# A change to a kernel

A Trainium2 kernel in raw Bass. Each change is traced through the code before it is run; then its result is given, and at the end why.

## The inputs

From the reference program:

~~~python
D_MODEL = 1024
BATCH = 1
SEQ = 256
DEPTH = 4
HEAD_DIM = 128
N_HEADS = D_MODEL // HEAD_DIM
N_DIFF_HEADS = D_MODEL // (2 * HEAD_DIM)
D_FF = 2816
ROPE_THETA = 500000.0
ROT_DIM = HEAD_DIM // 4
Q_BLOCK = 128
N_MIXERS = 3
EPS = 1e-6
NEG = -1e30
SB_NEG = -1e4
N_SB = (DEPTH + 2) // 3
N_DIFF = (DEPTH + 1) // 3
N_FOX = DEPTH // 3
kernel_name = "hybrid_sb_diff_fox_macaron"
F32 = jnp.float32
_drawn_inputs = setup_inputs
def setup_inputs(seed: int = 0) -> dict:
    key = jax.random.key(seed)
    ks = jax.random.split(key, 13)
    D, F = D_MODEL, D_FF
    x = jax.random.normal(ks[0], (BATCH, SEQ, D), F32)
    norm_g = 1.0 + 0.02 * jax.random.normal(ks[1], (DEPTH, 3, D), F32)
    final_g = 1.0 + 0.02 * jax.random.normal(ks[2], (D,), F32)
    ffn_w_gate = jax.random.normal(ks[3], (DEPTH, 2, D, F), F32) * D ** -0.5
    ffn_w_up = jax.random.normal(ks[4], (DEPTH, 2, D, F), F32) * D ** -0.5
    ffn_w_down = jax.random.normal(ks[5], (DEPTH, 2, F, D), F32) * F ** -0.5
    w_qkv = jax.random.normal(ks[6], (DEPTH, D, 3 * D), F32) * D ** -0.5
    w_o = jax.random.normal(ks[7], (DEPTH, D, D), F32) * D ** -0.5
    diff_lambda = 0.1 * jax.random.normal(ks[8], (N_DIFF, 4, HEAD_DIM), F32)
    diff_subln_g = 1.0 + 0.02 * jax.random.normal(ks[9], (N_DIFF, 2 * HEAD_DIM), F32)
    fox_w_f = jax.random.normal(ks[10], (N_FOX, D, N_HEADS), F32) * 0.5 * D ** -0.5
    fox_b_f = 2.0 + 0.1 * jax.random.normal(ks[11], (N_FOX, N_HEADS), F32)
    return {"x": x, "norm_g": norm_g, "final_g": final_g,
            "ffn_w_gate": ffn_w_gate, "ffn_w_up": ffn_w_up, "ffn_w_down": ffn_w_down,
            "w_qkv": w_qkv, "w_o": w_o,
            "diff_lambda": diff_lambda, "diff_subln_g": diff_subln_g,
            "fox_w_f": fox_w_f, "fox_b_f": fox_b_f}
def setup_inputs(seed=0):
    import zlib
    import numpy as np
    out = dict(_drawn_inputs(seed))
    spreads = {}
    factors = {'final_g': 7.805, 'diff_subln_g': 14.876, 'fox_b_f': 31.064, 'fox_w_f': 8.0}
    for name, (base, spread) in spreads.items():
        noise = np.random.default_rng([zlib.crc32(name.encode()), seed]).standard_normal(out[name].shape)
        drawn = base * np.exp(spread * noise) if base else spread * noise
        out[name] = __import__('jax').numpy.asarray(drawn.astype(out[name].dtype))
    for name, factor in factors.items():
        out[name] = (out[name] * factor).astype(out[name].dtype)
    return out
~~~

## The kernel

This version passes the check below. Parts that the changes do not touch are left out, as marked.

~~~python
import math
from contextlib import ExitStack
import numpy as np
import concourse.bass as bass
from concourse import mybir
F32 = mybir.dt.float32
F32R = mybir.dt.float32r
ALU = mybir.AluOpType
ACT = mybir.ActivationFunctionType
AX_X = mybir.AxisListType.X
P = 128
D, T, FF, DEPTH = 1024, 256, 2816, 4
HD = 128
DT = D // P
TB = T // P
COLS = 256
CHUNK = DT * COLS
HALF = CHUNK // 2
# ... lines 19 to 22 left out
CHUNKS = DEPTH * (2 * FFN_CHUNKS + ATT_CHUNKS)
NORMS = 3 * DEPTH + 1
V_BANK = 2, 3, 2, 0
APART = 1, 2, 0, 3
BANKS = 4
# ... lines 28 to 33 stand in the diff
SCALE = HD ** -0.5
EPS = 1e-6
NEG = -1e30
TRI = T + P
# ... lines 38 to 48 stand in the diff
FFN_ORDER = ([("top", 0), ("bottom", 0)]
             + [x for u in range(1, UNITS) for x in (("top", u), ("bottom", u), ("down", u - 1))]
             + [("down", UNITS - 1)])
def constants():
    c = np.zeros((P, C_END), np.float32)
    a = np.arange(P)
# ... lines 55 to 59 left out
    strict = np.where(a[:, None] < a[None, :], 0.0, NEG)
    causal = np.where(a[None, :] <= a[:, None], 0.0, NEG)
    for at, mask in ((C_STRICT_T, strict), (C_CAUSAL, causal)):
        c[:, at:at + P] = mask
        c[:, at + 2 * P:at + 3 * P] = mask
# ... lines 65 to 76 stand in the diff
    for layer in range(DEPTH):
        for part in range(3):
            att = part == 1
            out.append((layer, 3 * layer + part, chunk, att, layer if att else ffn))
# ... lines 81 to 83 left out
def trunk(nc, stream, x_in, gains, consts, lam_in, subln_in, wf_in, bf_in, final_in, out):
    with ExitStack() as ctx:
        def sb(name, shape, dt=F32):
            return ctx.enter_context(nc.sbuf_tensor(name, shape, dt))
        def sem(name):
            return ctx.enter_context(nc.semaphore(name))
        raw = sb("raw", [P, RAW, CHUNK])
# ... lines 91 to 99 left out
        q_t = sb("q_t", [P, 2, T])
        k_t = sb("k_t", [P, 2, T])
        w_t = sb("w_t", [P, 2, TRI])
        cst = sb("cst", [P, C_END])
# ... lines 104 to 121 left out
        lam_e = sb("lam_e", [P, 2])
        lam = sb("lam", [P, 2])
# ... lines 124 to 129 stand in the diff
        acc = ctx.enter_context(nc.psum_tensor("acc", [P, 4, 512], F32))
        work = ctx.enter_context(nc.psum_tensor("work", [P, 4, 512], F32))
        raw_loaded = [sem(f"raw_loaded{i}") for i in range(RAW)]
        ident_loaded, const_loaded, gain_loaded = sem("ident_loaded"), sem("const_loaded"), sem("gain_loaded")
# ... lines 134 to 142 left out
        mean_ready, r_col_ready = sem("mean_ready"), sem("r_col_ready")
# ... lines 144 to 146 left out
        h_hi_ready, h_split = sem("h_hi_ready"), sem("h_split")
        down_used = sem("down_used")
# ... lines 149 to 155 stand in the diff
        mix_in = sem("mix_in")
        mixed_psum = sem("mixed_psum")
        logw_ready = sem("logw_ready")
        w_ready = sem("w_ready")
        pv_psum = sem("pv_psum")
        raw_half_loaded, hi_half_ready, lo_half_ready = sem("raw_half_loaded"), sem("hi_half_ready"), sem("lo_half_ready")
        osq_ready, ovar_psum, ovar_ready, or_ready, on_ready = (
# ... lines 163 to 168 stand in the diff
        const_ready, idle_ready = sem("const_ready"), sem("idle_ready")
        dve_step, act_step = sem("dve_step"), sem("act_step")
        acc_early, x_early, r_apart_ready = sem("acc_early"), sem("x_early"), sem("r_apart_ready")
        y_ready, stored = sem("y_ready"), sem("stored")
        last_gained_ready, last_ready = sem("last_gained_ready"), sem("last_ready")
        ones = cst[:, C_ONES:C_ONES + P]
        ident = cst[:, C_IDENT:C_IDENT + P]
        later = cst[:, C_LATER:C_LATER + P]
        cum = cst[:, C_CUM:C_CUM + 2 * P]
        strict_t = cst[:, C_STRICT_T:C_STRICT_T + TRI]
# ... lines 179 to 185 stand in the diff
        attn = work[:, 2:4, 0:TRI]
        last_gained = wide_flat[:, 0:HALF_D]
# ... lines 188 to 192 left out
        both = lambda a: a.unsqueeze(1).broadcast_to([a.shape[0], 2, a.shape[1]])
        flat = lambda a: a.rearrange("p a b -> p (a b)")
        halves = lambda ap: ap.rearrange("p (h t) -> p h t", h=2)
# ... lines 196 to 201 left out
        def turned(bank):
# ... lines 203 to 220 left out
        def slot_free(eng, c, turn=0):
# ... lines 222 to 224 left out
            layer, n, c0, att, no = [p for p in phases() if p[2] <= c][-1]
# ... lines 226 to 234 left out
            elif what == "v":
                eng.wait_ge(v_psum, layer * PAIRS + j // 2 * 2 + 2)
            elif what == "o":
                eng.wait_ge(out_used, layer * (PAIRS - 1) + j + 1)
            else:
                eng.wait_ge(qk_psum, 2 * (layer * PAIRS + j) + (what == "k") + 1)
        block = ctx.enter_context(nc.Block())
        @block.sync
# ... lines 243 to 256 stand in the diff
                sp.wait_ge(lo_ready, c - RAW + 1)
                load(c, c)
            for tile, source in ((cst[:, 0:C_IDENT], consts[:, 0:C_IDENT]), (cst[:, C_LATER:], consts[:, C_LATER:]), (lam_q[:], lam_in), (subln[:], subln_in),
                                 (wf[:], wf_in), (bf[:], bf_in), (final_gain[:], final_in)):
                sp.dma_start(tile, source).then_inc(const_loaded, 16)
            rounds = CHUNKS // RAW - PEELED
            with sp.Fori(0, rounds) as turn:
                for k in range(RAW):
                    sp.wait_ge(lo_ready, turn * RAW + ((PEELED - 1) * RAW + k + 1))
                    load(RAW + k, turn * RAW + (PEELED * RAW + k))
            for c in range((rounds + PEELED) * RAW, CHUNKS):
                sp.wait_ge(lo_ready, c - RAW + 1)
                load(c, c)
            for i, bank in enumerate(banks_of(NORMS - 1)):
                cols = slice(bank // TB * HALF_D, (bank // TB + 1) * HALF_D)
                if i == BANKS - 1:
                    sp.wait_ge(last_ready, 1)
                    sp.dma_start(out[:, bank % TB, cols], last_gained).then_inc(stored, 16)
                else:
                    sp.wait_ge(y_ready, i + 1)
                    sp.dma_start(out[:, bank % TB, cols], x_part(bank)).then_inc(stored, 16)
            sp.wait_ge(stored, 16 * BANKS)
        @block.gpsimd
        def _(pool):
# ... lines 281 to 283 left out
            for n in range(NORMS - 1):
                pool.wait_ge(mean_ready, n + 1)
                nc.gpsimd.tensor_tensor(r_col[:, 0:1], mean[:, 0:1], half_neg[:, 0:1], ALU.pow)
                nc.gpsimd.tensor_tensor(r_col[:, 1:2], mean[:, 1:2], half_neg[:, 1:2], ALU.pow).then_inc(r_col_ready, 1)
                if n == 3 * KINDS.index(DIFF) + 1:
                    pool.wait_ge(ovar_ready, PAIRS)
                    nc.gpsimd.tensor_tensor(r_apart[:, 0:1], mean_apart[:, 0:1], half_neg[:, 0:1], ALU.pow)
                    nc.gpsimd.tensor_tensor(r_apart[:, 1:2], mean_apart[:, 1:2], half_neg[:, 1:2],
                                            ALU.pow).then_inc(r_apart_ready, 1)
            for tb in range(TB):
                pool.wait_ge(mean_ready, NORMS + tb)
                nc.gpsimd.tensor_tensor(r_col[:, tb:tb + 1], mean[:, tb:tb + 1], half_neg[:, tb:tb + 1],
                                        ALU.pow).then_inc(r_col_ready, 1)
        @block.scalar
        def _(act):
# ... lines 299 to 303 left out
            def hi(c, turn=0):
                act.wait_ge(raw_loaded[c % RAW], 16 * (c // RAW + 1) + turn * (16 * RING // RAW))
                slot_free(act, c, turn)
                nc.scalar.activation(w_hi[:, c % RING, :], raw[:, c % RAW, :], ACT.Copy).then_inc(hi_ready, 1)
            def first_hi(half):
                if half == 0:
                    act.wait_ge(raw_half_loaded, 16)
                    nc.scalar.activation(w_hi[:, 0, 0:HALF], raw[:, 0, 0:HALF], ACT.Copy).then_inc(hi_half_ready, 1)
                else:
                    act.wait_ge(raw_loaded[0], 16)
                    nc.scalar.activation(w_hi[:, 0, HALF:], raw[:, 0, HALF:], ACT.Copy).then_inc(hi_ready, 1)
                    split[0] = 1
            def split_to(c):
                while split[0] <= min(c, CHUNKS - 1):
                    hi(split[0])
                    split[0] += 1
            def ffn(layer, n, c0, _, f):
                split_to(c0 + (4 if n else 3))
                def hidden_hi(u, turn):
                    act.wait_ge(h_psum, u + 1 + turn * 2)
                    nc.scalar.activation(m_hi[:, u % 2 * 2:u % 2 * 2 + 2, :], halves(unit_bank(u, 0)),
                                         ACT.Copy).then_inc(h_hi_ready, 1)
                def step(s, c, turn):
# ... lines 327 to 336 left out
                    if s == 0:
                        act.wait_ge(r_col_ready, n + 1)
# ... lines 339 to 351 left out
            def attention(layer, n, c0, _, kind):
                first = layer * PAIRS
                kind = KINDS[layer]
                def values(j):
                    split_to(c0 + ATT_ORDER.index(("v", j)) + 3)
                    act.wait_ge(v_psum, first + j + 1)
                    if j == 0:
                        act.wait_ge(r_col_ready, n + 1)
                    half, tb = j // TB, j % TB
                    nc.scalar.activation(v[:, tb, half * HALF_D:(half + 1) * HALF_D], work[:, V_BANK[j], :],
                                         ACT.Identity, scale=r_col[:, tb:tb + 1]).then_inc(v_ready, 1)
                act.preload_act_table_set("natural_log_exp_and_others")
                values(0)
                values(1)
# ... lines 366 to 371 stand in the diff
                    own_step()
                    nc.scalar.activation(fg[:, 1], fg[:, 1], ACT.Exp, scale=-1.0).then_inc(act_step, 1)
# ... lines 374 to 377 left out
                def weights(b):
                    if kind == STICK:
                        act.wait_ge(logw_ready, KINDS[:layer].count(STICK) * PAIRS + b - first + 1)
                        nc.scalar.activation(w_t[:], s_b, ACT.Exp).then_inc(w_ready, 1)
                    else:
                        maps = 1 if kind == DIFF else 2
                        act.wait_ge(mixed_psum, b + 1)
                        nc.scalar.activation(w_t[:, 0:maps], attn[:, 0:maps], ACT.Copy).then_inc(w_ready, 1)
                def mix(b):
                    act.wait_ge(pv_psum, b + 1)
                    slot = 2 * (b % 2)
                    if kind != DIFF:
                        nc.scalar.activation(m_hi[:, slot:slot + 2, :], halves(work[:, 0, :]),
                                             ACT.Copy).then_inc(mix_hi_ready, 1)
                        return
                    if b == first + PAIRS - 1:
# ... lines 394 to 398 left out
                        nc.scalar.activation(scratch[:, 2, 0:2 * T], work[:, 0, :], ACT.Square).then_inc(osq_ready, 1)
                        return
                    nc.scalar.activation(head_out, work[:, 0, :], ACT.Copy)
                    nc.scalar.activation(scratch[:, 2, 0:2 * T], work[:, 0, :], ACT.Square).then_inc(osq_ready, 1)
# ... lines 403 to 454 left out
            def gained_hi(n, bank):
                act.wait_ge(turned_ready, BANKS * n + bank + 1)
                nc.scalar.activation(xg_part(xg_hi, bank), turned_gained(bank), ACT.Copy).then_inc(xg_hi_ready, 1)
            def next_input(n):
# ... lines 459 to 477 left out
                else:
                    for i in range(BANKS):
                        square_sum(n, i)
                    act.wait_ge(last_gained_ready, 1)
# ... lines 482 to 487 stand in the diff
            for phase in phases():
                (attention if phase[3] else ffn)(*phase)
                next_input(phase[1] + 1)
        @block.vector
        def _(dve):
            split = [0]
            own = [0]
            def done(ins):
                own[0] += 1
                ins.then_inc(dve_step, 1)
                dve.wait_ge(dve_step, own[0])
            def lo(c, turn=0):
                dve.wait_ge(hi_ready, c + 1 + turn * RING)
                nc.vector.tensor_tensor(w_lo[:, c % RING, :], raw[:, c % RAW, :], w_hi[:, c % RING, :].bitcast(F32),
                                        ALU.subtract).then_inc(lo_ready, 1)
            def first_lo(half):
                if half == 0:
                    dve.wait_ge(hi_half_ready, 1)
                    nc.vector.tensor_tensor(w_lo[:, 0, 0:HALF], raw[:, 0, 0:HALF], w_hi[:, 0, 0:HALF].bitcast(F32),
                                            ALU.subtract).then_inc(lo_half_ready, 1)
                else:
                    dve.wait_ge(hi_ready, 1)
                    nc.vector.tensor_tensor(w_lo[:, 0, HALF:], raw[:, 0, HALF:], w_hi[:, 0, HALF:].bitcast(F32),
                                            ALU.subtract).then_inc(lo_ready, 1)
                    split[0] = 1
            def split_to(c):
                while split[0] <= min(c, CHUNKS - 1):
                    lo(split[0])
                    split[0] += 1
# ... lines 517 to 520 left out
            def norm_diag(n):
                dve.wait_ge(r_col_ready, n + 1)
                for tb in range(TB):
                    ins = nc.vector.tensor_scalar(r_diag[:, tb * P:(tb + 1) * P], ident, r_col[:, tb:tb + 1], None,
                                                  ALU.mult)
                ins.then_inc(r_diag_ready, 1)
            def norm_row(n):
                dve.wait_ge(r_row_psum, n // 3 + 1)
                nc.vector.tensor_copy(r_row[:], acc[:, 1, 0:T]).then_inc(r_row_ready, 1)
# ... lines 530 to 536 stand in the diff
                                            m_hi[:, u % 2 * 2:u % 2 * 2 + 2, :].bitcast(F32),
                                            ALU.subtract).then_inc(h_split, 1)
                def step(s, c, turn):
# ... lines 540 to 549 left out
                    if s == 0:
                        dve.wait_ge(r_col_ready, n + 1)
                    for tb in range(TB):
                        dve.wait_ge(silu_ready, u * TB + tb + 1 + turn * 4)
# ... lines 554 to 559 stand in the diff
                        body(turn)
                    split[0] = c0 + 3 * (UNITS - 2) - 1 + RING
                hidden_lo(f * UNITS + UNITS - 1, 0)
                split_to(c0 + FFN_CHUNKS + 1)
            def attention(layer, n, c0, _, kind):
                kind = KINDS[layer]
                first = layer * PAIRS
                if layer == 0:
                    dve.wait_ge(const_loaded, 16 * 7)
                split_to(c0 + 2)
                norm_mean(n)
                norm_diag(n)
                split_to(c0 + 3)
                norm_row(n)
                split_to(c0 + 4)
# ... lines 575 to 580 stand in the diff
                    done(nc.vector.tensor_tensor(lam[:, 0:1], lam_e[:, 0:1], lam_e[:, 1:2], ALU.subtract))
                    done(nc.vector.tensor_scalar(lam[:, 1:2], lam[:, 0:1], LAM_INIT, None, ALU.add))
                if kind == FOX:
# ... lines 584 to 590 left out
                    nc.vector.scalar_tensor_tensor(out=flat(fg[:, 3]), in0=flat(fg[:, 0]), scalar=0.0,
                                                   in1=flat(fg[:, 2]), op0=ALU.min,
                                                   op1=ALU.subtract).then_inc(logf_ready, 1)
# ... lines 594 to 602 left out
                def forget_bias():
                    for pair in range(PAIRS):
                        dve.wait_ge(bias_psum, pair + 1)
                        for h in range(2):
                            bank = work[:, 1 if pair % 2 else 3, h * T:(h + 1) * T]
                            head = 2 * pair + h
                            nc.vector.tensor_tensor(wide[:, head, 0:P], causal[:, 0:P], bank[:, 0:P], ALU.subtract)
                            ins = nc.vector.tensor_tensor(wide[:, head, P:TRI], causal[:, P:TRI], bank, ALU.subtract)
                        ins.then_inc(bias_ready, 1)
                    dve.wait_ge(bias_ready, PAIRS)
                def scale_qk(dst, bank, count, scale):
                    dve.wait_ge(qk_psum, count)
# ... lines 615 to 625 stand in the diff
                    nc.vector.tensor_tensor(s_b, s_a, attn, ALU.subtract).then_inc(logw_ready, 1)
                def mix(b):
                    slot = 2 * (b % 2)
                    dve.wait_ge(mix_hi_ready, b + 1)
                    nc.vector.tensor_tensor(m_lo[:, slot:slot + 2, :], halves(work[:, 0, :]),
                                            m_hi[:, slot:slot + 2, :].bitcast(F32),
                                            ALU.subtract).then_inc(mix_ready, 1)
# ... lines 633 to 636 left out
                def sub_norm(b):
                    dve.wait_ge(or_ready, b - first + 1)
                    nc.vector.tensor_tensor(halves(head_out), halves(head_out), both(scratch[:, 2, 0:T]),
                                            ALU.mult).then_inc(on_ready, 1)
# ... lines 641 to 662 left out
                def early_update(i):
                    if i < BANKS - 1:
                        dve.wait_ge(acc_early, i + 1)
                    else:
                        dve.wait_ge(out_used, (layer + 1) * (PAIRS - 1))
                    nc.vector.tensor_tensor(x_part(i), acc[:, i, :], x_part(i), ALU.add).then_inc(x_early, 1)
                def mask(a):
                    j = a - first
                    dve.wait_ge(scores_psum, a + 1)
                    if kind == STICK:
                        nc.vector.tensor_tensor(s_a, attn, both(strict_t), ALU.add).then_inc(scores_ready, 1)
# ... lines 674 to 686 left out
                    nc.vector.tensor_scalar(neg_max[:], row_max[:], -1.0, None, ALU.mult).then_inc(scores_ready, 1)
# ... lines 688 to 710 left out
                for j in range(PAIRS + 1):
                    a, b = first + j, first + j - 1
                    if j < PAIRS:
                        q_chunk = c0 + ATT_ORDER.index(("q", j))
                        if kind != DIFF or j == 0:
                            split_to(q_chunk + 3)
                        if not (kind == DIFF and j == 2):
                            scale_qk(q_t, 0, 2 * a + 1, SCALE)
                        split_to(q_chunk + 3)
# ... lines 720 to 726 stand in the diff
                            split_to(q_chunk + 4)
                    if kind == STICK and j in (2, 4):
                        log_weights(b)
                    if j < PAIRS:
                        scale_qk(k_t, 1, 2 * a + 2, 1.0)
# ... lines 732 to 738 stand in the diff
                        mix(b)
                    if j == PAIRS and kind == DIFF:
                        early_update(0)
                        early_update(1)
                        apart_split(b)
# ... lines 744 to 749 stand in the diff
                            split_to(q_chunk + (5 if j == 1 else 4))
                        sub_norm(b)
                        if j == 2:
                            split_to(q_chunk + 5)
# ... lines 754 to 766 left out
            def update(n, i, scale):
                bank = banks_of(n)[i]
                dve.wait_ge(acc_ready, BANKS * (n - 1) + i + 1)
                if n == 3 * KINDS.index(DIFF) + 2:
                    dve.wait_ge(r_apart_ready, 1)
                    dve.wait_ge(x_early, i + 1)
                    nc.vector.scalar_tensor_tensor(out=x_part(bank), in0=work[:, APART[i], :],
                                                   scalar=r_apart[:, bank % TB:bank % TB + 1], in1=x_part(bank),
                                                   op0=ALU.mult, op1=ALU.add).then_inc(x_updated, 1)
                    return
                nc.vector.scalar_tensor_tensor(out=x_part(bank), in0=acc[:, bank, :], scalar=scale, in1=x_part(bank),
                                               op0=ALU.mult, op1=ALU.add).then_inc(x_updated, 1)
            def gained(n, bank):
                by_row = gain[:, n, bank // TB * FIRST_KS:(bank // TB + 1) * FIRST_KS]
                dve.wait_ge(turned_psum, BANKS * n + bank + 1)
                nc.vector.tensor_tensor(turned_gained(bank), turned(bank),
                                        by_row.unsqueeze(2).broadcast_to([P, FIRST_KS, P]),
                                        ALU.mult).then_inc(turned_ready, 1)
            def gained_lo(n, bank):
                dve.wait_ge(xg_hi_ready, BANKS * n + bank + 1)
                nc.vector.tensor_tensor(xg_part(xg_lo, bank), turned_gained(bank), xg_part(xg_hi, bank).bitcast(F32),
                                        ALU.subtract).then_inc(xg_ready, 1)
# ... lines 789 to 829 left out
            def final_output(tb, half):
                dve.wait_ge(r_col_ready, NORMS + tb)
                part = x_part(TB * half + tb)
                nc.vector.scalar_tensor_tensor(out=part, in0=part, scalar=r_col[:, tb:tb + 1],
                                               in1=final_gain[:, half * HALF_D:(half + 1) * HALF_D],
                                               op0=ALU.mult, op1=ALU.mult).then_inc(y_ready, 1)
            def final_gained():
                dve.wait_ge(x_updated, BANKS * (NORMS - 1))
                nc.vector.tensor_tensor(last_gained, x_part(3), final_gain[:, HALF_D:], ALU.mult).then_inc(last_gained_ready, 1)
# ... lines 839 to 844 left out
        def _(pe):
            def product(dst, a_hi, a_lo, b_hi, b_lo, start, stop, skip=False):
# ... lines 847 to 856 stand in the diff
            def contract_bank(c, slot, bank, first, last, dst=None):
                dst = acc[:, bank, :] if dst is None else dst
                tokens = slice(bank % TB * P, (bank % TB + 1) * P)
                cols = slice(bank // TB * HALF_D, (bank // TB + 1) * HALF_D)
                for t in range(2):
                    ins = product(dst, m_hi[:, slot + t, tokens], m_lo[:, slot + t, tokens],
# ... lines 863 to 882 left out
            def norm_row(n):
                pe.wait_ge(r_diag_ready, n // 3 + 1)
                nc.tensor.matmul(acc[:, 1, 0:T], ones, r_diag[:], start=True, stop=True).then_inc(r_row_psum, 1)
            def ffn(layer, n, c0, _, f):
                def gate_up(u, tb, c, ks):
                    tokens = slice(tb * P, (tb + 1) * P)
# ... lines 889 to 898 left out
                def gate_up_rest(u, tb, c, ks):
                    tokens = slice(tb * P, (tb + 1) * P)
# ... lines 901 to 906 left out
                def very_first_step(u):
# ... lines 908 to 910 left out
                    pe.wait_ge(ident_loaded, 16)
# ... lines 912 to 992 left out
            def attention(layer, n, c0, _, kind):
                kind = KINDS[layer]
                first = layer * PAIRS
                if layer == 0:
                    pe.wait_ge(const_loaded, 16 * 7)
                def values(js):
                    half = js[0] // 2
                    for part in range(2):
                        c = c0 + ATT_ORDER.index(("v", 2 * half + part))
                        pe.wait_ge(lo_ready, c + 1)
                        for j in js:
                            tokens = slice(j % TB * P, (j % TB + 1) * P)
                            if half == 0:
                                pe.wait_ge(xg_ready, BANKS * n + TB * part + j + 1)
                            for k in range(part * FIRST_KS, (part + 1) * FIRST_KS):
                                ins = product(work[:, V_BANK[j], :], xg_hi[:, k, tokens], xg_lo[:, k, tokens],
                                              wide_chunk(w_hi, c)[:, k % FIRST_KS, :],
                                              wide_chunk(w_lo, c)[:, k % FIRST_KS, :], start=k == 0, stop=k == DT - 1)
                            if part:
                                ins.then_inc(v_psum, 1)
                            elif j == 0:
                                turn_part(n, 3)
                def lambda_sums():
# ... lines 1016 to 1037 stand in the diff
                    nc.tensor.matmul(work[:, 3, 8:16], ones, fg[:, 3, 0, :], start=True, stop=False)
                    nc.tensor.matmul(work[:, 3, 8:16], cum[:, 0:P], fg[:, 3, 1, :], start=False,
                                     stop=True).then_inc(cum_psum, 1)
                def forget_bias(pairs):
                    pe.wait_ge(lf_wide_ready, 1)
                    for pair in pairs:
                        if pair == 1:
                            pe.wait_ge(qk_ready, 2 * first + 2)
# ... lines 1046 to 1053 left out
                def scores(a):
                    pe.wait_ge(qk_ready, 2 * a + 2)
# ... lines 1056 to 1066 left out
                def mixed(b):
                    pe.wait_ge(mix_in, b + 1)
                    for h in range(1 if kind == DIFF else 2):
                        bank = work[:, 2 + h, :]
                        if kind == STICK:
                            nc.tensor.matmul(bank[:, 0:TRI], later, s_c[:, h, :], start=True, stop=True)
                            ins = nc.tensor.matmul(bank[:, P:T], ones, s_c[:, h, T:TRI], start=False, stop=True,
                                                   skip_group_check=True)
                        else:
                            for at in range(0, TRI, P):
                                ins = nc.tensor.transpose(bank[:, at:at + P], s_a[:, h, at:at + P], ident)
                    ins.then_inc(mixed_psum, 1)
                def weighted_values(b):
                    pe.wait_ge(w_ready, b + 1)
                    for h in range(2):
                        bank, cols = work[:, 0, h * T:(h + 1) * T], slice((2 * (b - first) + h) * HD, (2 * (b - first) + h + 1) * HD)
                        w = w_t[:, 0 if kind == DIFF else h, :]
                        nc.tensor.matmul(bank, v[:, 0, cols], w[:, 0:T], start=True, stop=True)
                        ins = nc.tensor.matmul(bank[:, P:T], v[:, 1, cols], w[:, T:TRI], start=False, stop=True,
                                               skip_group_check=True)
                    ins.then_inc(pv_psum, 1)
                def output_squares(j):
                    pe.wait_ge(osq_ready, j)
                    nc.tensor.matmul(work[:, 3, 0:T], ones, scratch[:, 2, 0:T], start=True, stop=False)
                    nc.tensor.matmul(work[:, 3, 0:T], ones, scratch[:, 2, T:2 * T], start=False,
                                     stop=True).then_inc(ovar_psum, 1)
                def output(j, banks=(0, 1, 2, 3)):
                    c, b = c0 + ATT_ORDER.index(("o", j)), first + j
                    if banks[0] == 0:
                        pe.wait_ge(lo_ready, c + 1)
                        pe.wait_ge(mix_ready, b + 1)
                    if j == PAIRS - 1:
                        contract_last(c, 2 * (b % 2), n + 1)
                        return
                    if kind == DIFF and j == PAIRS - 2:
                        for bank in banks:
                            ins = contract_bank(c, 2 * (b % 2), bank, False, True)
                            ins.then_inc(acc_early if bank < BANKS - 1 else out_used, 1)
                        return
                    ins = contract_pair(c, 2 * (b % 2), j == 0, banks)
                    if banks[-1] == 3:
                        ins.then_inc(out_used, 1)
                def apart_squares():
                    pe.wait_ge(osq_ready, PAIRS)
                    for tb in range(TB):
                        for h in range(2):
                            at = h * T + tb * P
# ... lines 1114 to 1116 left out
                def output_apart():
# ... lines 1118 to 1121 left out
                    for i in range(BANKS):
                        if i == BANKS - 1:
                            pe.wait_ge(ovar_ready, PAIRS)
                        contract_bank(c, 2 * (b % 2), i, True, True, work[:, APART[i], :]).then_inc(acc_ready, 1)
# ... lines 1126 to 1129 left out
                for j in range(PAIRS):
# ... lines 1131 to 1134 left out
                    if j >= 2:
                        pe.wait_ge(osq_ready, j - 1) if kind == DIFF else pe.wait_ge(mix_ready, b)
# ... lines 1137 to 1143 left out
                    head_projection(c, 0, 1)
                    if kind == FOX and j == 1:
                        pe.wait_ge(bias_ready, PAIRS)
                    head_projection(c + 1, 1, 0)
                    if j == 0 and kind == FOX:
# ... lines 1149 to 1163 stand in the diff
                        values((3,))
                        if kind == FOX:
                            forget_bias((2, 3))
                            pe.wait_ge(bias_ready, 3)
                        if layer == 0:
                            pe.wait_ge(lam_exp, 1)
                        pe.wait_ge(v_ready, first + 3)
                        scores(a)
# ... lines 1172 to 1187 stand in the diff
                before, between = ((), (0, 1)) if kind == STICK else ((0, 1), (2,)) if kind == DIFF else ((0,), (1,))
                if before:
                    output(PAIRS - 2, before)
                mixed(last)
                output(PAIRS - 2, between)
# ... lines 1193 to 1201 left out
def kernel(x, norm_g, final_g, ffn_w_gate, ffn_w_up, ffn_w_down, w_qkv, w_o,
# ... lines 1203 to 1207 left out
    stream = np.empty((CHUNKS, P, CHUNK), np.float32)
# ... lines 1209 to 1211 left out
    half = lambda i: slice(i * HALF_D, (i + 1) * HALF_D)
    quarter = lambda w, i: wide_rows(w[half(i % 2), half(i // 2)])
    both = lambda a, b, i, u: wide_rows(np.concatenate([w[half(i), u * COLS:(u + 1) * COLS] for w in (a, b)], 1))
    chunks = []
    for layer in range(DEPTH):
        for part in range(3):
# ... lines 1218 to 1227 left out
        stream[c] = chunk
# ... lines 1229 to 1237 left out
        "wf": tiles(np.asarray(fox_w_f)[0]),
# ... lines 1239 to 1247 left out
~~~

## The check

Each version is built for the chip and then run in the instruction-level simulator with its race detector on. The run must end, and the outputs must be finite and agree with the reference within bounds. A version can fail by a data race, a semaphore race, a deadlock, NaN or inf, wrong values, a read of memory that it has not written, or a refusal by the build. The simulator fills memory that was never written with NaN and refuses most reads of bytes that still belong to an earlier tile.

## Change 1, to the kernel above

~~~diff
--- before.py
+++ after.py
@@ -28,6 +28,7 @@
 HALF_D = D // 2
 FIRST_KS = DT // 2
 PEELED = 4
+CONSTS = 7
 IDLE_TURNS = 8
 RAW = 3
 RING = 6
@@ -38,11 +39,12 @@
 ROWS = slice(0, P), slice(P, TRI)
 STICK, DIFF, FOX = range(3)
 KINDS = [i % 3 for i in range(DEPTH)]
+LAM_INIT = 0.8 - 0.6 * math.exp(-0.3 * KINDS.index(DIFF))
 ROT = 32
-LAM_INIT = 0.8 - 0.6 * math.exp(-0.3 * KINDS.index(DIFF))
 C_ONES, C_IDENT, C_LATER, C_CUM = 0, 128, 256, 384
-C_STRICT_T, C_CAUSAL, C_COS, C_SIN, C_ROT = 640, 1024, 1408, 1664, 1920
-C_END = 1952
+C_STRICT_T, C_CAUSAL, C_COS, C_SIN = 640, 1024, 1408, 1664
+C_END = 1920
+HALVES_SWAPPED = [(i + ROT // 2) % ROT for i in range(ROT)]
 ATT_ORDER = ([("v", 0), ("v", 1), ("q", 0), ("k", 0), ("v", 2), ("v", 3), ("q", 1), ("k", 1)]
              + [x for j in range(2, PAIRS) for x in (("q", j), ("k", j), ("o", j - 2))]
              + [("o", PAIRS - 2), ("o", PAIRS - 1)])
@@ -65,12 +67,9 @@
     half = ROT // 2
     inv = np.float32(500000.0) ** (-np.arange(half, dtype=np.float32) * np.float32(2.0) / np.float32(ROT))
     ang = (np.arange(T, dtype=np.float32)[:, None] * inv[None, :].astype(np.float32)).astype(np.float64).T
-    for at, f in ((C_COS, np.cos), (C_SIN, np.sin)):
-        c[0:half, at:at + T] = f(ang)
+    for at, f, sign in ((C_COS, np.cos, 1.0), (C_SIN, np.sin, -1.0)):
+        c[0:half, at:at + T] = sign * f(ang)
         c[half:ROT, at:at + T] = f(ang)
-    for m in range(half):
-        c[m + half, C_ROT + m] = -1.0
-        c[m, C_ROT + m + half] = 1.0
     return c
 def phases():
     out, chunk, ffn = [], 0, 0
@@ -124,6 +123,8 @@
         subln = sb("subln", [P, 2])
         subln_s = sb("subln_s", [P, 2])
         wf = sb("wf", [P, DT, 8])
+        wf_hi = sb("wf_hi", [P, DT, 8], F32R)
+        wf_lo = sb("wf_lo", [P, DT, 8], F32R)
         bf = sb("bf", [P, 8])
         fg = sb("fg", [P, 4, TB, 8])
         cum_col = sb("cum_col", [P, TB, 8])
@@ -149,7 +150,7 @@
         out_used = sem("out_used")
         v_psum, v_ready = sem("v_psum"), sem("v_ready")
         qk_psum, qk_ready = sem("qk_psum"), sem("qk_ready")
-        rope_in, rope_psum = sem("rope_in"), sem("rope_psum")
+        rope_in = sem("rope_in")
         scores_psum = sem("scores_psum")
         scores_ready = sem("scores_ready")
         exp_ready = sem("exp_ready")
@@ -163,6 +164,7 @@
             sem("osq_ready"), sem("ovar_psum"), sem("ovar_ready"), sem("or_ready"), sem("on_ready"))
         mix_hi_ready, mix_ready = sem("mix_hi_ready"), sem("mix_ready")
         lam_in_ready, lam_psum, lam_exp, lam_ready = sem("lam_prod"), sem("lam_psum"), sem("lam_exp"), sem("lam_ready")
+        wf_hi_ready, wf_ready = sem("wf_hi_ready"), sem("wf_ready")
         f_psum, f_ready, f_ln, logf_ready = sem("f_psum"), sem("f_ready"), sem("f_ln"), sem("logf_ready")
         cum_psum, lf_wide_ready, bias_psum, bias_ready = (
             sem("cum_psum"), sem("lf_wide_ready"), sem("bias_psum"), sem("bias_ready"))
@@ -179,7 +181,6 @@
         causal = cst[:, C_CAUSAL:C_CAUSAL + TRI]
         cos = cst[0:ROT, C_COS:C_COS + T]
         sin = cst[0:ROT, C_SIN:C_SIN + T]
-        rot = cst[0:ROT, C_ROT:C_ROT + ROT]
         xg_hi, xg_lo = xg[:, 0], xg[:, 1]
         wide_flat = wide[:].rearrange("p a b -> p (a b)")
         squares = [wide_flat[:, (BANKS + i) * HALF_D:(BANKS + i + 1) * HALF_D] for i in range(2)]
@@ -243,14 +244,11 @@
         def _(sp):
             def load(c, chunk):
                 sp.dma_start(raw[:, c % RAW, :], stream[chunk]).then_inc(raw_loaded[c % RAW], 16)
-            sp.dma_start(cst[:, C_IDENT:C_LATER], consts[:, C_IDENT:C_LATER]).then_inc(ident_loaded, 16)
             for half in range(2):
                 cols = slice(half * HALF_D, (half + 1) * HALF_D)
                 sp.dma_start(x[:, :, cols], x_in[:, :, cols]).then_inc(x_loaded[half], 16)
                 if half == 0:
                     sp.dma_start(gain[:], gains).then_inc(gain_loaded, 16)
-                part = slice(half * HALF, (half + 1) * HALF)
-                sp.dma_start(raw[:, 0, part], stream[0, :, part]).then_inc(raw_loaded[0] if half else raw_half_loaded, 16)
             for c in range(1, RAW):
                 load(c, c)
             for c in range(RAW, PEELED * RAW):
@@ -366,6 +364,9 @@
                 if layer == 0:
                     act.wait_ge(lam_psum, 1)
                     nc.scalar.activation(lam_e[:], work[:, 3, 0:2], ACT.Exp).then_inc(lam_exp, 1)
+                if layer == 0:
+                    act.wait_ge(const_loaded, 16 * CONSTS)
+                    nc.scalar.activation(wf_hi[:], wf[:], ACT.Copy).then_inc(wf_hi_ready, 1)
                 if kind == FOX:
                     act.wait_ge(f_ready, 1)
                     nc.scalar.activation(fg[:, 1], fg[:, 0], ACT.Abs).then_inc(act_step, 1)
@@ -482,6 +483,10 @@
                     act.wait_ge(r_col_ready, NORMS + 1)
                     nc.scalar.activation(last_gained, last_gained, ACT.Identity,
                                          scale=r_col[:, 1:2]).then_inc(last_ready, 1)
+            act.dma_start(cst[:, C_IDENT:C_LATER], consts[:, C_IDENT:C_LATER]).then_inc(ident_loaded, 16)
+            for half in range(2):
+                part = slice(half * HALF, (half + 1) * HALF)
+                act.dma_start(raw[:, 0, part], stream[0, :, part]).then_inc(raw_loaded[0] if half else raw_half_loaded, 16)
             act.wait_ge(const_ready, 1)
             nc.scalar.activation(warm[:], half_neg[:, 0:1], ACT.Silu)
             next_input(0)
@@ -530,7 +535,9 @@
             def ffn(layer, n, c0, _, f):
                 split_to(c0 + 2)
                 norm_mean(n)
-                split_to(c0 + 4)
+                if n == 0:
+                    dve.wait_ge(r_col_ready, 1)
+                split_to(c0 + (4 if n else 3))
                 def hidden_lo(u, turn):
                     dve.wait_ge(h_hi_ready, u + 1 + turn * 2)
                     nc.vector.tensor_tensor(m_lo[:, u % 2 * 2:u % 2 * 2 + 2, :], halves(unit_bank(u, 0)),
@@ -554,6 +561,8 @@
                         nc.vector.scalar_tensor_tensor(out=h_sb[u % 2][tb], in0=unit_bank(u, tb)[:, COLS:2 * COLS],
                                                        scalar=r_col[:, tb:tb + 1], in1=silu_sb[tb], op0=ALU.mult,
                                                        op1=ALU.mult).then_inc(h_ready, 1)
+                    if s == 0:
+                        split_to(c0 + 4)
                     split_next(2)
                 for turns, body in ffn_steps(step, c0):
                     with dve.Fori(0, turns) as turn:
@@ -575,6 +584,9 @@
                 if layer == 0:
                     lp = lam_q[:].rearrange("p (a b) -> p a b", b=2)
                     nc.vector.tensor_tensor(lam_p[:], lp[:, :, 0], lp[:, :, 1], ALU.mult).then_inc(lam_in_ready, 1)
+                if layer == 0:
+                    dve.wait_ge(wf_hi_ready, 1)
+                    nc.vector.tensor_tensor(wf_lo[:], wf[:], wf_hi[:].bitcast(F32), ALU.subtract).then_inc(wf_ready, 1)
                 if kind == DIFF:
                     nc.vector.tensor_scalar(subln_s[:], subln[:], 1.0 - LAM_INIT, None, ALU.mult)
                     dve.wait_ge(lam_exp, 1)
@@ -615,11 +627,12 @@
                     nc.vector.scalar_tensor_tensor(out=dst[:], in0=halves(work[:, bank, :]), scalar=scale,
                                                    in1=both(r_row[:]), op0=ALU.mult,
                                                    op1=ALU.mult).then_inc(rope_in if kind == DIFF else qk_ready, 1)
-                def rotate(dst, bank, k):
+                def rotate(dst, k):
                     turned = wide[0:ROT, 0:2, 0:T]
-                    dve.wait_ge(rope_psum, k)
+                    dve.wait_ge(rope_in, k)
+                    done(nc.vector.stream_shuffle(turned, dst[0:ROT], HALVES_SWAPPED))
                     nc.vector.tensor_tensor(dst[0:ROT], dst[0:ROT], both(cos), ALU.mult)
-                    done(nc.vector.tensor_tensor(turned, halves(work[0:ROT, bank, :]), both(sin), ALU.mult))
+                    done(nc.vector.tensor_tensor(turned, turned, both(sin), ALU.mult))
                     nc.vector.tensor_tensor(dst[0:ROT], dst[0:ROT], turned, ALU.add).then_inc(qk_ready, 1)
                 def log_weights(b):
                     dve.wait_ge(mixed_psum, b + 1)
@@ -720,7 +733,7 @@
                         if kind == FOX and j == 0:
                             forget_cums()
                         if kind == DIFF:
-                            rotate(q_t, 0, 2 * j + 1)
+                            rotate(q_t, 2 * j + 1)
                         if kind == STICK and j in (1, 3):
                             log_weights(b)
                         if kind == STICK or kind == DIFF and j < 2 or kind == FOX and j != 1:
@@ -732,7 +745,7 @@
                         if kind == FOX and j == 1:
                             split_to(q_chunk + 4)
                         if kind == DIFF:
-                            rotate(k_t, 1, 2 * j + 2)
+                            rotate(k_t, 2 * j + 2)
                         if kind == FOX and j == 0:
                             forget_bias()
                     if j and kind != DIFF:
@@ -744,6 +757,7 @@
                         early_update(2)
                         early_update(3)
                         apart_mean()
+                        dve.wait_ge(r_apart_ready, 1)
                     elif j and kind == DIFF:
                         sub_norm_mean(b)
                         if j < PAIRS:
@@ -847,10 +861,10 @@
                 nc.tensor.matmul(dst, a_hi, b_hi, start=start, stop=False, skip_group_check=skip)
                 nc.tensor.matmul(dst, a_hi, b_lo, start=False, stop=False, skip_group_check=skip)
                 return nc.tensor.matmul(dst, a_lo, b_hi, start=False, stop=stop, skip_group_check=skip)
-            def project(dst, c, col, row_of=None):
+            def project(dst, c, col, between=None):
                 for k in range(DT):
-                    if row_of is not None and k == DT // 2:
-                        norm_row(row_of)
+                    if between is not None and k == DT // 2:
+                        between()
                     ins = product(dst, proj(w_hi, c)[:, k, col:col + P], proj(w_lo, c)[:, k, col:col + P],
                                   xg_hi[:, k, :], xg_lo[:, k, :], start=k == 0, stop=k == DT - 1)
                 return ins
@@ -1016,22 +1030,18 @@
                     pe.wait_ge(lam_in_ready, 1)
                     nc.tensor.matmul(work[:, 3, 0:2], ones, lam_p[:], start=True, stop=True).then_inc(lam_psum, 1)
                 def forget_logits():
+                    pe.wait_ge(wf_ready, 1)
                     for tb in range(TB):
+                        tokens = slice(tb * P, (tb + 1) * P)
                         for k in range(DT):
-                            for part in (xg_hi, xg_lo):
-                                ins = nc.tensor.matmul(
-                                    work[:, 3, tb * 8:(tb + 1) * 8], part[:, k, tb * P:(tb + 1) * P].bitcast(F32),
-                                    wf[:, k, :], start=k == 0 and part is xg_hi, stop=k == DT - 1 and part is xg_lo)
+                            ins = product(work[:, 3, tb * 8:(tb + 1) * 8], xg_hi[:, k, tokens], xg_lo[:, k, tokens],
+                                          wf_hi[:, k, :], wf_lo[:, k, :], start=k == 0, stop=k == DT - 1)
                     ins.then_inc(f_psum, 1)
-                def head_projection(c, bank, h):
+                def head_projection(c, bank, h, between=None):
                     pe.wait_ge(lo_ready, c + 1)
-                    ins = project(work[:, bank, h * T:(h + 1) * T], c, h * P)
+                    ins = project(work[:, bank, h * T:(h + 1) * T], c, h * P, between)
                     if h:
                         ins.then_inc(qk_psum, 1)
-                def rotate(t, bank, j, k):
-                    pe.wait_ge(rope_in, 2 * j + k)
-                    nc.tensor.matmul(work[0:ROT, bank, :], rot, flat(t[0:ROT]), start=True,
-                                     stop=True).then_inc(rope_psum, 1)
                 def forget_cums():
                     pe.wait_ge(logf_ready, 1)
                     nc.tensor.matmul(work[:, 3, 0:8], cum[:, 0:P], fg[:, 3, 0, :], start=True, stop=True)
@@ -1149,15 +1159,11 @@
                         forget_cums()
                     if j == 0 and layer == 0:
                         lambda_sums()
-                    if kind == DIFF:
-                        rotate(q_t, 0, j, 1)
-                    if j:
+                    if j and kind != DIFF:
                         mixed(b)
-                    head_projection(c + 1, 1, 1)
+                    head_projection(c + 1, 1, 1, (lambda: mixed(b)) if j and kind == DIFF else None)
                     if j == 0:
                         values((2,))
-                        if kind == DIFF:
-                            rotate(k_t, 1, j, 2)
                         if kind == FOX:
                             forget_bias((0, 1))
                         pe.wait_ge(qk_ready, 2 * a + 1)
@@ -1172,16 +1178,15 @@
                         continue
                     pe.wait_ge(qk_ready, 2 * a + 1)
                     weighted_values(b)
-                    if kind == DIFF:
-                        rotate(k_t, 1, j, 2)
-                    if kind == DIFF:
+                    if kind == DIFF and j == 1:
+                        head_projection(c0 + ATT_ORDER.index(("q", 2)), 0, 0, lambda: output_squares(1))
+                    elif kind == DIFF:
+                        output(j - 2, (0,))
                         output_squares(j)
-                    if kind == DIFF and j == 1:
-                        head_projection(c0 + ATT_ORDER.index(("q", 2)), 0, 0)
-                    if j == 2:
+                        if j == 2:
+                            output(0, (1, 2, 3))
+                    elif j == 2:
                         output(0)
-                    if kind == DIFF and j == 3:
-                        output(1, (0,))
                     scores(a)
                 last = first + PAIRS - 1
                 output(PAIRS - 3, (1, 2, 3) if kind == DIFF else (0, 1, 2, 3))
~~~

### Trace

1. Hunks in order.
 - Constants: `CONSTS = 7`, `C_ROT` dropped, `C_END = 1920`, `HALVES_SWAPPED` added, first half of the sine table negated.
 - Buffers `wf_hi`, `wf_lo` (F32R, 64 elements per partition each); semaphore `rope_psum` dropped; `wf_hi_ready`, `wf_ready` added; the `rot` slice dropped.
 - Sync queue loses the `ident_loaded` load and the two halves of chunk 0; the scalar queue gains them.
 - Scalar: `wf_hi` copy in layer 0. Vector: `wf_lo` subtract in layer 0.
 - Vector `ffn`: an `r_col_ready` wait at n == 0, with chunk 4 split later, inside step 0.
 - Vector `rotate`: `stream_shuffle` into `wide` instead of reading a PSUM product.
 - Vector: `r_apart_ready` wait after `apart_mean()`.
 - PE: `project` takes a `between` callback; `forget_logits` uses split products; `rotate` is gone; in the DIFF layer `mixed(b)`, `output_squares` and `output` are reordered around the projections (work banks 0, 1, 2, 3).

2. Constants. The old matrix has `c[m + half, C_ROT + m] = -1.0`, so turned[m] = -q[m+16] and turned[m+16] = q[m]. The new mask is (i+16) mod 32, and the sine rows 0 to 15 carry -1. Thus turned[0] = -sin·q[16] and turned[16] = sin·q[0]. This agrees. A 16-partition swap is symmetric, so the direction of the mask does not matter.

3. Startup loads. Is raw slot 0 written from two queues without order? The scalar queue sends its halves before any compute, raising `raw_half_loaded` to 16 and `raw_loaded[0]` to 16. The next load of slot 0 is chunk 3 on sync, after `sp.wait_ge(lo_ready, c - RAW + 1)` = 1, and the first `lo` follows `hi_ready` 1. In `first_hi(1)` the waits are on the second half, while the first half has its own semaphore, taken in `first_hi(0)`. `ident_loaded` still gets one 16. Closed.

4. `wf`. The sync loop issues seven increments of `const_loaded`: two for `cst`, then `lam_q`, `subln`, `wf`, `bf`, `final_gain`. The scalar wait on 112 therefore covers `wf`. Does the vector wait on `wf_hi_ready` in layer 0 form a cycle? Scalar first needs `lam_psum`, which needs PE's `lambda_sums`, which needs `lam_in_ready`; vector raises that on the line before. PE reaches `lambda_sums` after v chunks 0 and 1, q chunk 2 and k chunk 3 of that layer, and vector has already run `split_to(c0 + 4)`. The printed lines show no cycle; lines 1137 to 1143 are left out. `forget_logits` waits `wf_ready` 1, and the vector subtract has written `wf_lo` by then. The operands of `product` are all F32R, as in the projections.

5. Vector `ffn` at n == 0. `r_col_ready` 1 comes from the pool after `mean_ready` 1, raised by `norm_mean(n)` one line earlier or in its left-out body. Chunks 0 to 3 are split before step 0 and chunk 4 within it; for later n the inner `split_to(c0 + 4)` has nothing left to do. Closed.

6. `rotate` on vector. `rope_in` is raised only by `scale_qk` in the single DIFF layer, so 2j+1 and 2j+2 count its q and k calls. The shuffle reads `dst[0:ROT]`, and `done` waits for it before `dst` is overwritten by the cosine product. The second `done` waits for the sine product, issued after the cosine product on the same FIFO engine. The add then reads both. All operands start in partition 0. Closed.

7. Removed PE `rotate`. Its wait on `rope_in` also showed that vector had read q bank 0. The next write of bank 0 is `weighted_values(b)` or `values((3,))`, both after `pe.wait_ge(qk_ready, 2*a + 1)`, raised after the scale. Bank 1 is next written after `scores(a)`, which waits `qk_ready` 2a+2. Closed.

8. `mixed(b)` inside `head_projection(c + 1, 1, 1, ...)`. It writes work bank 2 (one map in DIFF) while the open group is in bank 1, so the groups do not share a zero region. It still precedes `qk_psum` 2a+2, so no wait has moved behind that count. Closed.

9. The j == 1 projection in DIFF. Old order:
 `weighted_values(b)`, then `rotate(k_t, 1, j, 2)`, then `output_squares(j)`, then `head_projection(c0 + ATT_ORDER.index(("q", 2)), 0, 0)`.
 New: `weighted_values(b)`, then `head_projection(..., 0, 0, lambda: output_squares(1))`.
 `weighted_values` for pair 0 fills `work[:, 0, 0:T]` and `work[:, 0, T:2T]`, raising `pv_psum`. Scalar's `mix(b)` then waits `pv_psum` and runs `activation(head_out, work[:, 0, :], ACT.Copy)` and a Square of `work[:, 0, :]`, the latter raising `osq_ready` to 1.
 The new projection has bank 0 and h 0, so `project` writes `work[:, 0, 0:256]`, with `start=k == 0`. Question: what holds k = 0 until scalar has read the bank?

10. Test of step 9. `output_squares(1)` contains `pe.wait_ge(osq_ready, j)`, but `between()` is called only at `k == DT // 2` = 4. Four k steps of three products each, twelve matmuls, are issued into bank 0 before it. The only wait in front is `pe.wait_ge(lo_ready, c + 1)` for the q2 chunk. `ATT_ORDER` puts q1 at 6 and q2 at 8. In vector iteration j = 1, `split_to(q_chunk + 3)` splits through 9 before `rotate(q_t, 3)`, and hence before the `qk_ready` count that PE awaits ahead of `weighted_values`. So `lo_ready` is already high and supplies no order with scalar's read. `qk_ready` 2a+1 is also met before `weighted_values` is issued, so it says nothing about the read that follows.

11. Could the read be ordered another way? Scalar cannot start before `pv_psum`, raised by the last `weighted_values` matmul; PE's next matmul follows that directly. The guard shows `if j >= 2: pe.wait_ge(osq_ready, j - 1)` for DIFF, which comes in iteration 2, after this write. Nothing printed orders the two. The Trainium skill's PSUM page says a TensorE write and a ScalarE read on one bank and quadrant at once is a collision; here the addresses overlap as well, on all partitions. The first product also overwrites the pair-0 head output with `start=True`.

12. Remaining places. At j = 2 and j = 3, `output(j - 2, (0,))` runs before `output_squares(j)`; it waits `mix_ready` of pairs 0 and 1, which depend on squares 1 and 2, already issued. It writes acc bank 0, not a work bank. `r_apart_ready` needs `ovar_ready` PAIRS and the mean from `apart_mean()`, both ahead of the new vector wait by the printed order. No cycle is seen.

13. Weighing. Layer 0 and the startup show no fault. In layer 1, at j = 1, PE writes `work[:, 0, 0:256]` while scalar's Copy and Square of pair 0 read it, with the `osq_ready` wait twelve matmuls too late. This holds on every schedule, because no semaphore joins the two accesses. Wrong values would follow, but the unordered access comes first. The forecast is a data race on work bank 0.

Verdict before the run: it fails with a data race (chance of passing: 4 in 100).

### Result

The version failed with a data race.

~~~text
PsumBankConflict: PSUM bank conflict (core 0): Activation READ(work) and the earlier PE WRITE(work) both use PSUM bank 4, partitions 0-31, and nothing orders them: the earlier instruction is PE instruction #3529 and engine Activation is only synchronized with PE instructions through #3524.
Prior Instruction I-5893 :  PE Matmult out=[dt.float32@work_set:[[2048, 128], [1, 256]]] in=[dt.float32r@xg_set+2304:[[4096, 128], [1, 256]], dt.float32r@w_hi_set+6400:[[12288, 128], [1, 128]]] start_tensor_calc=False stop_tensor_calc=False tile_size=(128, 128) tile_position=(0, 0) 
Current Instruction I-764 : ACT Activation wait:S[pv_psum]>=5 out=[dt.float32@scratch_set+2304:[[3072, 128], [1, 512]]] in=[dt.float32@work_set:[[2048, 128], [1, 512]], 0, 1, 0] func=ActivationFunctionType.Copy 
~~~

## Trying a fix

Steps 9 to 11 found this fault. `pv_psum` >= 5 is pair 0 of layer 1; PE #3529 is the fifth product after #3524, at k = 1 of the q2 projection, before the callback's wait. A repair needs `osq_ready` >= 1 ahead of k = 0; a separate wait keeps `output_squares(1)` in the middle.

~~~diff
--- before.py
+++ after.py
@@ -1180,4 +1180,5 @@
                     weighted_values(b)
                     if kind == DIFF and j == 1:
+                        pe.wait_ge(osq_ready, 1)
                         head_projection(c0 + ATT_ORDER.index(("q", 2)), 0, 0, lambda: output_squares(1))
                     elif kind == DIFF:
~~~

The Square raises `osq_ready` after the Copy on the scalar queue, so both reads of work bank 0 precede the projection. The Square needs only `pv_psum`, already issued, so the wait adds no cycle; the old order waited at the same point. The callback's second wait is then already met, and its group lies in bank 3, apart from the open one in bank 0. What remains is a fault later in the run, in the reordered outputs or in left-out lines. Chance of passing: 87 in 100.

The patched version passed the check.

The run bears out the cause: with `osq_ready` awaited ahead of k = 0, no fault showed in the simulator (the patched version was not run on a chip). The patch cures the race and keeps `output_squares(1)` in the middle of the projection. It gives up the overlap of the first four k steps with ScalarE's reads, which was the race itself. The "fifth product" above is the fifth matmul: three for k = 0, then the second of the three for k = 1. That the wait adds no cycle rests also on the place of `mix(b)` in ScalarE's queue, which lies in left-out lines; the pass supports it. The change's other hunks passed together; none was tested alone.

## Why change 1 failed

The rule comes from the message and the Trainium skill's PSUM page: a TensorE write and a ScalarE read in one bank and quadrant must be ordered. Before the change, `output_squares(j)` with its wait stood ahead of the projection and protected the bank. On silicon the unordered accesses could end in a collision error or wrong reads, and the projection writes over the half of the bank that holds half of the head output (not run).

The trace in hindsight. Steps 9 to 11 decided it, and their recount holds: q1 is at 6 and q2 at 8, `split_to(q_chunk + 3)` reaches 9, and the guard `if j >= 2` comes too late. Step 4 found no cycle in the printed lines and left lines 1137 to 1143 unread. The doubts closed in steps 2 to 8 and 12 concern lines that the patched version keeps, so its pass supports those closures, in the simulator only. No second fault was named, and none showed.

To carry over. When a wait is moved into a callback partway through an accumulation, check whether the matmuls issued before the callback write a PSUM bank that this wait was guarding for another engine's access.
